# A change to a kernel

A Trainium2 kernel in Tile. Each change is traced through the code before it is run; then its result is given, and at the end why.

## The inputs

From the reference program:

~~~python
D_MODEL = 1024
BATCH = 1
SEQ = 256
DEPTH = 2
HEAD_DIM = 64
A_GROUPS = 4
A_CHUNK = 128
A_GROUP_DIM = 128
A_WIDTH = A_GROUPS * A_GROUP_DIM
B_PATTERNS = ((128, 1), (512, 4), (2048, 16))
B_GROUPS = len(B_PATTERNS)
B_HEADS_PER_GROUP = 4
B_WIDTH = B_GROUPS * B_HEADS_PER_GROUP * HEAD_DIM
B_OUT = B_HEADS_PER_GROUP * HEAD_DIM
B_QBLOCK = 128
C_HEADS = 8
C_WIDTH = C_HEADS * HEAD_DIM
C_QBLOCK = 128
N_BRANCH = 3
SPLIT_A = 2 * A_WIDTH
SPLIT_B = SPLIT_A + 3 * B_WIDTH
SPLIT_C = SPLIT_B + 3 * C_WIDTH
IN_COLS = SPLIT_C + N_BRANCH * D_MODEL
D_FF = 2816
EPS = 1e-6
kernel_name = "hybrid_gated_gmlp_dilated_stickbreaking_block"
_first_inputs = setup_inputs
_narrow_inputs = setup_inputs
~~~

The reference program's inputs, by name, type and shape:

~~~text
x: float32 [1, 256, 1024]
ffn1_pre_g: float32 [2, 1024]
ffn1_wi: float32 [2, 1024, 5632]
ffn1_wo: float32 [2, 2816, 1024]
ffn1_post_g: float32 [2, 1024]
mix_pre_g: float32 [2, 1024]
w_in: float32 [2, 1024, 7936]
a_ln_g: float32 [2, 512]
a_ln_b: float32 [2, 512]
a_ws: float32 [2, 4, 128, 128]
a_bs: float32 [2, 4, 128]
w_pa: float32 [2, 512, 1024]
w_pb: float32 [2, 256, 1024]
w_pc: float32 [2, 512, 1024]
w_o: float32 [2, 1024, 1024]
mix_post_g: float32 [2, 1024]
ffn2_pre_g: float32 [2, 1024]
ffn2_wi: float32 [2, 1024, 5632]
ffn2_wo: float32 [2, 2816, 1024]
ffn2_post_g: float32 [2, 1024]
~~~

## The kernel

This version passes the check below.

~~~python
import numpy as np
import heapq
import concourse.bass as bass
import concourse.tile as tile
from concourse import mybir
from concourse._compat import with_exitstack
from concourse.masks import make_identity
F32 = mybir.dt.float32
F32R = mybir.dt.float32r
AF = mybir.ActivationFunctionType
ALU = mybir.AluOpType
P = 128
DM = 1024
SEQ = 256
DEPTH = 2
DFF = 2816
NT = 2
KD = 8
NCH = DFF // 256
HD = 64
EPS = 1e-6
NEG = -1.0e30
UNITS = 106
NOSYNC = mybir.DependencyInfo(mybir.DependencyClass.NoSync, mybir.DependencyReason.DATA)
HOT = 60
HOT2 = 60
HF = (slice(0, 512), slice(512, 1024))
def f32(ap):
    return ap.bitcast(F32)
class Flag:
    on = False
class Clock:
    def __init__(self):
        self.now, self.ev, self.n, self.busy = 0.0, [], 0, False
    def start(self, co, delay=0.0):
        self.n += 1
        heapq.heappush(self.ev, (self.now + delay, self.n, co))
    def tick(self):
        if self.busy:
            return
        self.busy = True
        while self.ev and self.ev[0][0] <= self.now:
            co = heapq.heappop(self.ev)[2]
            try:
                self.start(co, next(co))
            except StopIteration:
                pass
        self.busy = False
    def pe(self, us):
        self.now += us
        self.tick()
    def until(self, cond):
        while not cond():
            assert self.ev
            self.now = max(self.now, self.ev[0][0])
            self.tick()
@with_exitstack
def trunk(ctx, tc, x, wpk, gains, lnp, wst, bst, consts, out, depth=DEPTH):
    nc = tc.nc
    V, S, G, T = nc.vector, nc.scalar, nc.gpsimd, nc.tensor
    ck = Clock()
    cp = ctx.enter_context(tc.tile_pool(name="cp", bufs=1))
    rp = ctx.enter_context(tc.tile_pool(name="rp", bufs=2))
    sp = ctx.enter_context(tc.tile_pool(name="sp", bufs=4))
    psc = ctx.enter_context(tc.tile_pool(name="psc", bufs=4, space=bass.MemoryType.PSUM))
    pmm = ctx.enter_context(tc.tile_pool(name="pmm", bufs=2, space=bass.MemoryType.PSUM))
    ptr = ctx.enter_context(tc.tile_pool(name="ptr", bufs=2, space=bass.MemoryType.PSUM))
    cnt = [0]
    def nm(s):
        cnt[0] += 1
        return f"{s}_{cnt[0]}"
    def sc_tile(n):
        return psc.tile([P, 512], F32, tag="sc", name=nm(n))
    def tr_tile(n):
        return ptr.tile([P, 512], F32, tag="tr", name=nm(n))
    def w3_tile(n):
        return sp.tile([P, 768], F32, tag="w3", name=nm(n), bufs=4)
    NU = UNITS * depth
    RING = 8
    raws, halves, place = {}, {}, {}
    st_ = {"dma": 0, "pos": 0, "ring": 0, "free": RING}
    def dma_to(n):
        while st_["dma"] < min(n, NU):
            u = st_["dma"]
            t = rp.tile([P, 2048], F32, tag="raw", name=f"raw{u}", bufs=2)
            for q in range(2 if u == 0 else 1):
                c = slice(1024 * q, 1024 * q + 1024) if u == 0 else slice(0, 2048)
                nc.sync.dma_start(t[:, c], wpk[u][:, c])
            raws[u] = t
            st_["dma"] += 1
    def splitter():
        for u in range(NU):
            dma_to(u + 2)
            halves[u] = []
            for q in range(2):
                gate = place.get(u)
                while st_["free"] <= 0 if gate is None else not gate.on:
                    yield 0.2
                    gate = place.get(u)
                if gate is not None:
                    h = sp.tile([P, 1024], F32R, tag="q4", name=f"hi{u}_{q}", bufs=9)
                    lo = sp.tile([P, 1024], F32R, tag="q4", name=f"lo{u}_{q}", bufs=9)
                else:
                    st_["free"] -= 1
                    h = rp.tile([P, 1024], F32R, tag="hi", name=f"hi{u}_{q}", bufs=RING)
                    lo = rp.tile([P, 1024], F32R, tag="lo", name=f"lo{u}_{q}", bufs=RING)
                r = raws[u][:, 1024 * q:1024 * q + 1024]
                S.copy(h, r)
                V.tensor_sub(lo, r, f32(h))
                halves[u].append((h, lo))
                yield 1.2
    def wcols(u, c, n):
        h, lo = halves[u][c // 1024]
        c %= 1024
        return h[:, c:c + n], lo[:, c:c + n]
    def take(n):
        u0 = st_["pos"]
        st_["pos"] += n
        return list(range(u0, u0 + n))
    def have(u, q):
        ck.until(lambda: u in halves and len(halves[u]) > q)
    def release(u):
        if u not in place:
            st_["free"] += 1
    ident = cp.tile([P, P], F32, tag="ident", name="ident")
    make_identity(nc, ident)
    mh = cp.tile([P, 1], F32, tag="mh", name="mh")
    G.memset(mh, -0.5)
    xs = [cp.tile([P, DM], F32, tag=f"x{tt}", name=f"x{tt}") for tt in range(NT)]
    gl = {}
    def gain(i, issue=False):
        if i not in gl and i < 6 * depth:
            t = sp.tile([P, DM], F32, tag="gain", name=f"gain{i}", bufs=2)
            d = (G if i else nc.sync).dma_start(t, gains[i:i + 1, :].broadcast_to([P, DM]))
            gl[i] = t
            if issue:
                return d
        return gl.get(i)
    nc.sync.dma_start(xs[0], x[0:P, :])
    gain(0)
    dma_to(1)
    nc.sync.dma_start(xs[1], x[P:SEQ, :])
    dma_to(2)
    cst = cp.tile([P, 1792], F32, tag="cst", name="cst")
    mB = [cst[:, 768:1152], cst[:, 0:768]]
    nU = cst[:, 1152:1280]
    nO = cst[:, 1280:1408]
    mC = cst[:, 1408:1792]
    hh = cp.tile([P, NT, KD, P], F32R, tag="hh", name="hh")
    hl = cp.tile([P, NT, KD, P], F32R, tag="hl", name="hl")
    hready = [None, None]
    lastpow = [None]
    def rstd_of(s0, s1, mul=1.0):
        r = sp.tile([P, 2], F32, tag="st", name=nm("rs"), bufs=8)
        e = EPS / (mul * mul)
        if s1 is None:
            i = G.tensor_scalar(r[:, 0:1], s0, e, None, op0=ALU.add)
        else:
            i = G.tensor_scalar(r[:, 0:1], s0, s1, e, op0=ALU.add, op1=ALU.add)
        if lastpow[0] is not None:
            tc.add_manual_dep(i.ins, lastpow[0].ins.name, NOSYNC, reason="Pool order")
        lastpow[0] = G.tensor_tensor(r[:, 1:2], r[:, 0:1], mh, op=ALU.pow)
        return r[:, 1:2]
    def hilo(h_out, l_out, src):
        with tc.high_priority(offset=HOT2):
            S.copy(h_out, src)
            V.tensor_sub(l_out, src, f32(h_out))
    def to_T(src, tt, k0, n, h_dst, l_dst):
        tr = tr_tile("tr")
        for k in range(n):
            T.transpose(tr[:, k * P:(k + 1) * P], src[:, k * P:(k + 1) * P], ident)
        ck.pe(0.108 * n)
        v = tr[:, 0:n * P].rearrange("p (k t) -> p k t", t=P)
        hilo(h_dst[:, tt, k0:k0 + n, :], l_dst[:, tt, k0:k0 + n, :], v)
    def prenorm(tt, gi, flag, st=None):
        xn = sp.tile([P, DM], F32, tag="xn", name=nm("xn"), bufs=2)
        st = sp.tile([P, 2], F32, tag="ss", name=nm("ss"), bufs=4)
        for i, h in enumerate(HF):
            with tc.high_priority(offset=HOT):
                S.activation(xn[:, h], xs[tt][:, h], AF.Square, scale=DM ** -0.5, accum_out=st[:, i:i + 1])
            if i == 0:
                yield 1.2
        r = rstd_of(st[:, 0:1], st[:, 1:2])
        yield 1.9
        gn = gain(gi)
        with tc.high_priority(offset=HOT):
            for h in HF:
                V.scalar_tensor_tensor(xn[:, h], xs[tt][:, h], r, gn[:, h], op0=ALU.mult, op1=ALU.mult)
        yield 1.0
        for i, h in enumerate(HF):
            to_T(xn[:, h], tt, 4 * i, 4, hh, hl)
            yield 0.7
        flag.on = True
    def post_sq(acc, yn, st, i, mul):
        with tc.high_priority(offset=HOT):
            S.activation(yn[:, HF[i]], acc[i], AF.Square, scale=DM ** -0.5 / mul, accum_out=st[:, i:i + 1])
    def chain(tt, gi, acc, yn, st, mul, nxt):
        post_sq(acc, yn, st, 1, mul)
        r = rstd_of(st[:, 0:1], st[:, 1:2], mul)
        yield 1.7
        for i, h in enumerate(HF):
            gn = gain(gi)
            with tc.high_priority(offset=HOT):
                V.scalar_tensor_tensor(yn[:, h], acc[i], r, gn[:, h], op0=ALU.mult, op1=ALU.mult)
                V.tensor_add(xs[tt][:, h], xs[tt][:, h], yn[:, h])
            if nxt is None:
                nc.sync.dma_start(out[tt * P:(tt + 1) * P, h], xs[tt][:, h])
            yield 1.2
        if nxt is not None:
            f = Flag()
            hready[tt] = f
            yield from prenorm(tt, nxt, f)
    def mm3(o, ah, al, bh, bl, first, stop, n=512):
        T.matmul(o, ah, bh, start=first, stop=False)
        T.matmul(o, ah, bl, start=False, stop=False)
        T.matmul(o, al, bh, start=False, stop=stop)
        ck.pe(3 * (n / 2400 + 0.003))
    def chunk512(us, tt, rel):
        ck.until(lambda: hready[tt].on)
        ps = pmm.tile([P, 512], F32, tag="mm", name=nm("mm"))
        for k in range(KD):
            u = us[k // 4]
            have(u, k % 4 // 2)
            h, l = wcols(u, (k % 4) * 512, 512)
            mm3(ps, hh[:, tt, k, :], hl[:, tt, k, :], h, l, k == 0, k == KD - 1)
            if rel and k % 2:
                release(u)
        return ps
    def kunit(acc, unit, ah, al, tt, k0, ks, ktot, rel, half_done=None):
        order = [(k, hf) for hf in range(2) for k in range(2)] if half_done else \
                [(k, hf) for k in range(2) for hf in range(2)]
        for i, (k, hf) in enumerate(order):
            have(unit, k)
            h, l = wcols(unit, k * 1024 + hf * 512, 512)
            mm3(acc[hf], ah[:, tt, k0 + k, :], al[:, tt, k0 + k, :], h, l,
                ks + k == 0, ks + k == ktot - 1)
            if half_done and i == 1:
                half_done()
            if rel and (i in (2, 3) if half_done else i % 2):
                release(unit)
    def finish(tt, gi, acc, unit, ah, al, k0, ks, ktot, rel, mul, nxt):
        yn = sp.tile([P, DM], F32, tag="xn", name=nm("yn"), bufs=2)
        st = sp.tile([P, 2], F32, tag="ss", name=nm("ss"), bufs=4)
        kunit(acc, unit, ah, al, tt, k0, ks, ktot, rel, lambda: post_sq(acc, yn, st, 0, mul))
        co = chain(tt, gi, acc, yn, st, mul, nxt)
        ck.start(co, 0.2)
        ck.tick()
    def ffn(gi, nxt, first):
        acc = [None, None]
        gT, gf = {}, {}
        always = Flag()
        always.on = True
        for i in (32, 33):
            place[st_["pos"] + i] = always
        def wi(us, j, tt, rel):
            ps = chunk512(us, tt, rel)
            if tt == 0:
                t = sp.tile([P, 2, NT, 2, P], F32R, tag="t4", name=nm("gT"), bufs=5)
                gT[j] = (t[:, 0], t[:, 1])
            f = gf[j, tt] = Flag()
            def co():
                sg = w3_tile("sg")
                S.activation(sg[:, 0:256], ps[:, 0:256], AF.Silu)
                V.tensor_mul(sg[:, 0:256], ps[:, 256:512], sg[:, 0:256])
                yield 2.0
                to_T(sg, tt, 0, 2, *gT[j])
                yield 1.0
                f.on = True
            c = co()
            ck.start(c, 0.2)
        def wo(unit, j, tt, rel):
            ck.until(lambda: gf[j, tt].on)
            if acc[tt] is None:
                acc[tt] = [sc_tile("acc"), sc_tile("acc")]
            if j == NCH - 1:
                finish(tt, gi + 1, acc[tt], unit, *gT[j], 0, 2 * j, 2 * NCH, rel, 0.5, nxt)
            else:
                kunit(acc[tt], unit, *gT[j], tt, 0, 2 * j, 2 * NCH, rel)
        ua, ub = take(2), take(2)
        order = ((ua, 0, 0), (ua, 0, 1), (ub, 1, 0), (ub, 1, 1)) if first else \
                ((ua, 0, 0), (ub, 1, 0), (ua, 0, 1), (ub, 1, 1))
        for w, j, tt in order:
            wi(w, j, tt, tt == 1)
        for j in range(2, NCH - 1):
            uo = take(1)[0]
            wo(uo, j - 2, 0, False)
            wo(uo, j - 2, 1, True)
            us = take(2)
            wi(us, j, 0, False)
            wi(us, j, 1, True)
        us, uo = take(2), take(3)
        for tt in range(NT):
            wi(us, NCH - 1, tt, tt == 1)
            for i in range(3):
                wo(uo[i], NCH - 3 + i, tt, tt == 1)
    def mixer(l, gi, nxt):
        def big(n):
            return sp.tile([P, 1024], F32, tag="q4", name=nm(n), bufs=9)
        ln = sp.tile([P, 2, 512], F32, tag="t4", name=nm("ln"), bufs=5)
        for i in range(2):
            G.dma_start(ln[:, i, :], lnp[l, i:i + 1, :].broadcast_to([P, 512]))
        ws = sp.tile([P, 4, P], F32, tag="ws", name=nm("ws"), bufs=1)
        G.dma_start(ws, wst[l].rearrange("p (g t) -> p g t", g=4))
        G.affine_select(out=ws, in_=ws, pattern=[[0, 4], [1, P]], compare_op=ALU.is_ge,
                        fill=0.0, base=0, channel_multiplier=-1)
        bs = sp.tile([P, 4], F32, tag="bs", name=nm("bs"), bufs=1)
        G.dma_start(bs, bst[l])
        def yt(n):
            return tuple(sp.tile([P, NT, n, P], F32R, tag="t4", name=nm("yT"), bufs=5) for _ in range(2))
        yT = {"A": yt(4)}
        t = sp.tile([P, 2, NT, 2, P], F32R, tag="t4", name=nm("yT"), bufs=5)
        yT["B"] = (t[:, 0], t[:, 1])
        yT["C"] = yt(4)
        u_ = big("u").rearrange("p (t c) -> p t c", t=2)
        v_ = big("v").rearrange("p (t c) -> p t c", t=2)
        yA = [Flag(), Flag()]
        last_gelu = [None]
        def branchA(tt, ps):
            last_gelu[0] = S.activation(v_[:, tt, :], ps, AF.Gelu_apprx_tanh)
            yield 1.0
            v = v_[:, tt, :]
            st = sp.tile([P, 8], F32, tag="bn", name=nm("bn"), bufs=2)
            V.bn_stats(st[:, 0:6], v)
            V.bn_aggr(st[:, 6:8], st[:, 0:6])
            r = rstd_of(st[:, 7:8], None)
            yield 2.2
            V.tensor_scalar(v, v, st[:, 6:7], r, op0=ALU.subtract, op1=ALU.mult)
            V.tensor_mul(v, v, ln[:, 0, :])
            V.tensor_add(v, v, ln[:, 1, :])
            yield 6.0
            tr = tr_tile("sv")
            for g in range(4):
                T.matmul(tr[:, g * P:(g + 1) * P], ws[:, g, :], v[:, g * P:(g + 1) * P],
                         start=True, stop=True)
            ck.pe(0.87)
            yield 0.2
            for g in range(4):
                sl = slice(g * P, (g + 1) * P)
                V.scalar_tensor_tensor(u_[:, tt, sl], tr[:, sl], bs[:, g:g + 1], u_[:, tt, sl],
                                       op0=ALU.add, op1=ALU.mult)
            yield 3.0
            to_T(u_[:, tt, :], tt, 0, 4, *yT["A"])
            yA[tt].on = True
        ua, ub = take(2), take(2)
        for tt in range(NT):
            ps = chunk512(ua, tt, tt == 1)
            S.activation(u_[:, tt, :], ps, AF.Gelu_apprx_tanh)
            ps = chunk512(ub, tt, tt == 1)
            ck.start(branchA(tt, ps), 0.2)
        def qk(us, qscale):
            t = big("qk").rearrange("p (c t) -> p c t", c=4)
            for half in range(2):
                ps = sc_tile("qk")
                for cb in (2 * half, 2 * half + 1):
                    o = ps[:, (cb % 2) * 256:(cb % 2) * 256 + 256].rearrange("p (t c) -> p t c", t=2)
                    for k in range(KD):
                        have(us[k // 4], k % 4 // 2)
                        h, lo = wcols(us[k // 4], (k % 4) * 512 + cb * P, P)
                        mm3(o, h, lo, hh[:, :, k, :], hl[:, :, k, :], k == 0, k == KD - 1, 256)
                        if cb == 3 and k % 2:
                            release(us[k // 4])
                q = ps.rearrange("p (c t) -> p c t", c=2)
                if half:
                    S.copy(t[:, 2:4, :], q)
                elif qscale == 1.0:
                    V.tensor_copy(t[:, 0:2, :], q)
                else:
                    V.tensor_scalar(t[:, 0:2, :], q, qscale, None, op0=ALU.mult)
            return t
        qkB = [qk(take(2), 1.0) for _ in range(3)]
        ck.until(lambda: last_gelu[0] is not None)
        pre = S.preload_act_table_set("natural_log_exp_and_others")
        tc.add_manual_dep(pre.ins, last_gelu[0].ins.name, NOSYNC, reason="table order")
        vB = sp.tile([P, NT, 768], F32, tag="vB", name=nm("vB"), bufs=1)
        us = take(2)
        for tt in range(NT):
            S.copy(vB[:, tt, 0:512], chunk512(us, tt, tt == 1))
        u = take(1)[0]
        for tt in range(NT):
            ps = pmm.tile([P, 512], F32, tag="mm", name=nm("mmv"))
            for k in range(KD):
                have(u, k // 4)
                h, lo = wcols(u, k * 256, 256)
                mm3(ps[:, 0:256], hh[:, tt, k, :], hl[:, tt, k, :], h, lo, k == 0, k == KD - 1, 256)
                if tt == 1 and k % 4 == 3:
                    release(u)
            S.copy(vB[:, tt, 512:768], ps[:, 0:256])
        acts = []
        def act(*a, **k):
            i = S.activation(*a, **k)
            if not acts:
                tc.add_manual_dep(i.ins, pre.ins.name, NOSYNC, reason="table order")
            acts.append(i)
        doneB, doneC = Flag(), Flag()
        def softmax(scs, tt):
            w = 384 * (tt + 1)
            p = w3_tile("pB")[:, 0:w]
            st = sp.tile([P, 5], F32, tag="stB", name=nm("stB"), bufs=4)
            c = 0
            for i, sc in enumerate(scs):
                n = sc.shape[-1]
                V.tensor_tensor_reduce(out=p[:, c:c + n], in0=sc, in1=mB[tt][:, c:c + n], scale=HD ** -0.5,
                                       scalar=st[:, 0:1] if i else NEG, op0=ALU.add, op1=ALU.max,
                                       accum_out=st[:, i:i + 1])
                c += n
            i = len(scs) - 1
            G.tensor_scalar(st[:, 2:3], st[:, i:i + 1], -1.0, None, op0=ALU.mult)
            yield 0.5 + w * 0.00105
            act(p, p, AF.Exp, bias=st[:, 2:3], accum_out=st[:, 3:4])
            yield 0.5 + w * 0.00085
            V.reciprocal(st[:, 4:5], st[:, 3:4])
            V.tensor_scalar(p, p, st[:, 4:5], None, op0=ALU.mult)
            yield 0.4 + w * 0.0006
            return p
        def transp3(p, step, dst, on_act):
            tr = tr_tile("trB")
            for g in range(3):
                T.transpose(tr[:, g * P:(g + 1) * P], p[:, g * step:g * step + P], ident)
            ck.pe(0.33)
            src = tr[:, 0:384].rearrange("p (g t) -> p g t", g=3)
            if on_act:
                S.copy(dst, src)
            else:
                V.tensor_copy(dst, src)
        def branchB():
            for i in range(4):
                r0, pr = 64 * (i % 2), i // 2
                rs = slice(r0, r0 + 64)
                s0 = tr_tile("s0B")
                for g in range(3):
                    T.matmul(s0[:, g * P:g * P + P], qkB[g][rs, pr, 0:P], qkB[g][rs, 2 + pr, 0:P],
                             start=True, stop=True)
                ck.pe(0.66)
                s1 = [sc_tile("s1B"), sc_tile("s1B")[:, 0:256]]
                for g in range(3):
                    T.matmul(s1[g // 2][:, g % 2 * 256:g % 2 * 256 + 256], qkB[g][rs, pr, P:256], qkB[g][rs, 2 + pr, :],
                             start=True, stop=True)
                ck.pe(1.3)
                p0 = yield from softmax([s0[:, 0:384]], 0)
                pa = w3_tile("paB").rearrange("p (g t) -> p g t", g=3)
                transp3(p0, P, pa[:, :, 0:P], True)
                p1 = yield from softmax(s1, 1)
                pb = w3_tile("pbB")[:, 0:384].rearrange("p (g t) -> p g t", g=3)
                transp3(p1, 256, pa[:, :, P:256], True)
                transp3(p1[:, P:], 256, pb, False)
                yield 1.0
                av = tr_tile("avB")[rs, 0:256]
                for g in range(3):
                    c = (g * 4 + i) * HD
                    T.matmul(av, vB[:, 0, c:c + HD], pa[:, g, :], start=g == 0, stop=False)
                for g in range(3):
                    c = (g * 4 + i) * HD
                    T.matmul(av[:, P:256], vB[:, 1, c:c + HD], pb[:, g, :], start=False, stop=g == 2)
                ck.pe(1.95)
                hilo(yT["B"][0][rs, :, pr, :], yT["B"][1][rs, :, pr, :],
                     av.rearrange("p (t c) -> p t c", t=2))
                yield 1.0
            doneB.on = True
        def branchC():
            for hp in range(4):
                qt, pp = qkC[hp // 2], hp % 2
                zp = [sc_tile("z"), sc_tile("z")]
                for r in range(2):
                    rs = slice(64 * r, 64 * r + 64)
                    T.matmul(zp[r][:, 0:256], qt[rs, 2 + pp, 0:P], qt[rs, pp, :], start=True, stop=True)
                    T.matmul(zp[r][:, 256:384], qt[rs, 2 + pp, P:256], qt[rs, pp, P:256],
                             start=True, stop=True)
                ck.pe(1.3)
                yield 0.2
                z = sp.tile([P, 768], F32, tag="xn", name=nm("zC"), bufs=2).rearrange("p (r c) -> p r c", r=2)
                e = sp.tile([P, 768], F32, tag="xn", name=nm("eC"), bufs=2).rearrange("p (r c) -> p r c", r=2)
                for r in range(2):
                    V.tensor_add(z[:, r, :], zp[r][:, 0:384], mC)
                yield 1.1
                act(e, z, AF.Abs)
                yield 0.8
                act(e, e, AF.Exp, scale=-1.0)
                yield 0.8
                act(e, e, AF.Ln, bias=1.0)
                yield 1.2
                V.scalar_tensor_tensor(e, z, 0.0, e, op0=ALU.max, op1=ALU.add)
                yield 1.2
                cu = [sc_tile("cu"), sc_tile("cu")]
                for r in range(2):
                    T.matmul(cu[r][:, 0:256], nU, e[:, r, 0:256], start=True, stop=False)
                    T.matmul(cu[r][:, P:256], nO, e[:, r, 256:384], start=False, stop=True)
                    T.matmul(cu[r][:, 256:384], nU, e[:, r, 256:384], start=True, stop=True)
                ck.pe(1.74)
                yield 0.2
                for r in range(2):
                    V.tensor_add(z[:, r, :], cu[r][:, 0:384], z[:, r, :])
                yield 1.1
                act(e, z, AF.Exp)
                yield 1.2
                av = tr_tile("avC")
                for r in range(2):
                    rs = slice(64 * r, 64 * r + 64)
                    c = slice((2 * hp + r) * HD, (2 * hp + r + 1) * HD)
                    T.matmul(av[rs, 0:256], vC[:, 0, c], e[:, r, 0:256], start=True, stop=False)
                    T.matmul(av[rs, P:256], vC[:, 1, c], e[:, r, 256:384], start=False, stop=True)
                ck.pe(1.3)
                hilo(yT["C"][0][:, :, hp, :], yT["C"][1][:, :, hp, :],
                     av[:, 0:256].rearrange("p (t c) -> p t c", t=2))
                yield 0.5
            doneC.on = True
        qkC = [qk(take(2), HD ** -0.5) for _ in range(2)]
        ck.start(branchB(), 1.0)
        vC = big("vC").rearrange("p (t c) -> p t c", t=2)
        us = take(2)
        for tt in range(NT):
            S.copy(vC[:, tt, :], chunk512(us, tt, tt == 1))
        ck.start(branchC(), 1.0)
        gt = []
        for c in range(6):
            us = take(2)
            t = big("gate").rearrange("p (t c) -> p t c", t=2)
            for tt in range(NT):
                ps = chunk512(us, tt, tt == 1)
                if tt:
                    S.copy(t[:, tt, :], ps)
                else:
                    V.tensor_copy(t[:, tt, :], ps)
            gt.append(t)
        ck.until(lambda: doneB.on and doneC.on and yA[0].on and yA[1].on)
        for c in range(6):
            i = S.activation(gt[c], gt[c], AF.Sigmoid)
            tc.add_manual_dep(i.ins, acts[-1].ins.name, NOSYNC, reason="table order")
        m = [big("mg"), big("mg")]
        spare = [Flag(), Flag()]
        for i in range(2):
            place[st_["pos"] + 9 + i] = spare[i]
        def mT(tt, f):
            yield 1.4
            for i in range(2):
                to_T(m[tt][:, HF[i]], tt, 4 * i, 4, hh, hl)
                yield 1.2
            f.on = True
            spare[1].on = spare[1].on or tt == 1
        for bi, (b, n) in enumerate((("A", 2), ("B", 1), ("C", 2))):
            us = take(n)
            for tt in range(NT):
                acc = [sc_tile("pj"), sc_tile("pj")]
                def merge(hf):
                    g = gt[2 * bi + hf][:, tt, :]
                    o = m[tt][:, HF[hf]]
                    if bi == 0:
                        V.tensor_mul(o, acc[hf], g)
                    else:
                        V.tensor_mul(g, acc[hf], g)
                        V.tensor_add(o, o, g)
                for j, u in enumerate(us):
                    kunit(acc, u, *yT[b], tt, 2 * j, 2 * j, 2 * n, tt == 1,
                          (lambda: merge(0)) if j == n - 1 else None)
                merge(1)
                if bi == 2:
                    f = Flag()
                    hready[tt] = f
                    ck.start(mT(tt, f), 0.5)
            if bi == 1:
                spare[0].on = True
        us = take(4)
        for tt in range(NT):
            f = hready[tt]
            ck.until(lambda: f.on)
            acc = [sc_tile("wo"), sc_tile("wo")]
            for j in range(3):
                kunit(acc, us[j], hh, hl, tt, 2 * j, 2 * j, KD, tt == 1)
            finish(tt, gi + 1, acc, us[3], hh, hl, 6, 6, KD, tt == 1, 1.0, nxt)
    ck.start(splitter(), 7.0)
    for tt in range(NT):
        hready[tt] = Flag()
        co = prenorm(tt, 0, hready[tt])
        ck.start(co, 4.0 + 6 * tt)
    ck.until(lambda: lastpow[0] is not None)
    first = lastpow[0].ins.name
    for i in (gain(1, True), G.dma_start(cst, consts)):
        tc.add_manual_dep(i.ins, first, NOSYNC, reason="after the first norm")
    for l in range(depth):
        b = 6 * l
        ffn(b, b + 2, l == 0)
        gain(b + 3)
        mixer(l, b + 2, b + 4)
        gain(b + 5)
        ffn(b + 4, b + 6 if l + 1 < depth else None, False)
        if l + 1 < depth:
            gain(b + 7)
    while ck.ev:
        ck.until(lambda: not ck.ev)
def pack(inp):
    units = []
    def put_cols(w):
        for q in range(2):
            units.append(w[512 * q:512 * q + 512].reshape(4, P, 512).transpose(1, 0, 2).reshape(P, 2048))
    def put_rows(w):
        for q in range(w.shape[0] // 256):
            units.append(w[256 * q:256 * q + 256].reshape(2, P, 1024).transpose(1, 0, 2).reshape(P, 2048))
    def ffn(wi, wo):
        def c(j):
            put_cols(np.concatenate([wi[:, 256 * j:256 * j + 256], wi[:, DFF + 256 * j:DFF + 256 * j + 256]], 1))
        def o(j):
            put_rows(wo[256 * j:256 * j + 256])
        c(0)
        c(1)
        for j in range(2, NCH - 1):
            o(j - 2)
            c(j)
        c(NCH - 1)
        for j in range(NCH - 3, NCH):
            o(j)
    for l in range(DEPTH):
        ffn(inp["ffn1_wi"][l], inp["ffn1_wo"][l])
        w = inp["w_in"][l]
        put_cols(w[:, 0:512])
        put_cols(w[:, 512:1024])
        q, k, v = 1024, 1024 + 768, 1024 + 1536
        for g in range(3):
            put_cols(np.concatenate([w[:, q + 256 * g:q + 256 * g + 256], w[:, k + 256 * g:k + 256 * g + 256]], 1))
        put_cols(w[:, v:v + 512])
        units.append(w[:, v + 512:v + 768].reshape(8, P, 256).transpose(1, 0, 2).reshape(P, 2048))
        q, k, v = 3328, 3328 + 512, 3328 + 1024
        for g in range(2):
            put_cols(np.concatenate([w[:, q + 256 * g:q + 256 * g + 256], w[:, k + 256 * g:k + 256 * g + 256]], 1))
        put_cols(w[:, v:v + 512])
        for c in range(6):
            put_cols(w[:, 4864 + 512 * c:4864 + 512 * c + 512])
        put_rows(inp["w_pa"][l])
        put_rows(inp["w_pb"][l])
        put_rows(inp["w_pc"][l])
        put_rows(inp["w_o"][l])
        ffn(inp["ffn2_wi"][l], inp["ffn2_wo"][l])
    assert len(units) == UNITS * DEPTH
    return np.ascontiguousarray(np.stack(units))
def const_block():
    t = np.arange(P)[:, None]
    c = np.zeros((P, 1792), np.float32)
    for tt, o in ((1, 0), (0, 768)):
        n = (tt + 1) * P
        s = np.arange(n)[None, :]
        d = t + tt * P - s
        ok = [(d >= 0) & (d <= 128), (d >= 0) & (d % 4 == 0), (d >= 0) & (d % 16 == 0)]
        c[:, o:o + 3 * n] = np.where(np.concatenate(ok, 1), 0.0, NEG)
    j = np.arange(P)[None, :]
    c[:, 1152:1280] = np.where(t >= j, -1.0, 0.0)
    c[:, 1280:1408] = -1.0
    c[:, 1408:1536] = np.where(t < j, 0.0, NEG)
    c[:, 1664:1792] = c[:, 1408:1536]
    return c
def kernel(**inputs):
    import concourse.bacc as bacc
    from concourse.bass_utils import run_bass_kernel_spmd
    inp = {k: np.asarray(v) for k, v in inputs.items()}
    gains = np.stack([inp[n][l] for l in range(DEPTH) for n in
                      ("ffn1_pre_g", "ffn1_post_g", "mix_pre_g", "mix_post_g", "ffn2_pre_g", "ffn2_post_g")])
    arrays = {
        "x": np.ascontiguousarray(inp["x"].reshape(SEQ, DM)),
        "wpk": pack(inp),
        "gains": np.ascontiguousarray(gains),
        "lnp": np.ascontiguousarray(np.stack([inp["a_ln_g"], inp["a_ln_b"]], 1)),
        "wst": np.ascontiguousarray(inp["a_ws"].transpose(0, 3, 1, 2).reshape(DEPTH, P, 512)),
        "bst": np.ascontiguousarray(inp["a_bs"].transpose(0, 2, 1)),
        "consts": const_block(),
    }
    nc = bacc.Bacc("TRN2", target_bir_lowering=False, num_devices=1)
    args = [nc.dram_tensor(n, a.shape, F32, kind="ExternalInput").ap() for n, a in arrays.items()]
    out = nc.dram_tensor("out", (SEQ, DM), F32, kind="ExternalOutput").ap()
    with tile.TileContext(nc) as tc:
        trunk(tc, *args, out)
    r = run_bass_kernel_spmd(nc, [arrays], core_ids=[0])
    return r.results[0]["out"].reshape(1, SEQ, DM)
~~~

## The check

Each version is built for the chip and then run in the instruction-level simulator with its race detector on. The run must end, and the outputs must be finite and agree with the reference within bounds. A version can fail by a data race, a semaphore race, a deadlock, NaN or inf, wrong values, a read of memory that it has not written, or a refusal by the build. The simulator fills memory that was never written with NaN and refuses most reads of bytes that still belong to an earlier tile. Tile gives a tile its slot at its first write; tiles of one tag take their slots in the order in which the code first writes them, while other ready work may be reordered; a deadlock over slots is found when the kernel is built. The race detector takes semaphore waits and drains, with what follows from them, as order. Queue order serves between TensorE's matmuls and transposes, except in the row-tile case below; on another engine it does not order a compute instruction's write after an earlier compute instruction's read, whatever the distance. It also counts as data races, when nothing orders them, two engines on one PSUM bank and 32-partition quadrant, reads included; two matmuls from different row tiles of one tiling mode into one bank and quadrant; and two Pool instructions in which different Q7 cores both read or both write the same 16 partitions, the cores being counted from each operand's start partition. A wait on an engine's compute instruction covers its earlier compute instructions. Most reads of SBUF or PSUM bytes last written under another tensor's name are refused, padding included.

## Change 1, to the kernel above

~~~diff
--- before.py
+++ after.py
@@ -7,6 +7,7 @@
 from concourse.masks import make_identity
 F32 = mybir.dt.float32
 F32R = mybir.dt.float32r
+BF16 = mybir.dt.bfloat16
 AF = mybir.ActivationFunctionType
 ALU = mybir.AluOpType
 P = 128
@@ -79,13 +80,19 @@
     RING = 8
     raws, halves, place = {}, {}, {}
     st_ = {"dma": 0, "pos": 0, "ring": 0, "free": RING}
+    lastdma = [None]
+    def load(dst, src):
+        i = nc.sync.dma_start(dst, src)
+        if lastdma[0] is not None:
+            tc.add_manual_dep(i.ins, lastdma[0].ins.name, NOSYNC, reason="load order")
+        lastdma[0] = i
     def dma_to(n):
         while st_["dma"] < min(n, NU):
             u = st_["dma"]
             t = rp.tile([P, 2048], F32, tag="raw", name=f"raw{u}", bufs=2)
             for q in range(2 if u == 0 else 1):
                 c = slice(1024 * q, 1024 * q + 1024) if u == 0 else slice(0, 2048)
-                nc.sync.dma_start(t[:, c], wpk[u][:, c])
+                load(t[:, c], wpk[u][:, c])
             raws[u] = t
             st_["dma"] += 1
     def splitter():
@@ -128,30 +135,37 @@
     G.memset(mh, -0.5)
     xs = [cp.tile([P, DM], F32, tag=f"x{tt}", name=f"x{tt}") for tt in range(NT)]
     gl = {}
-    def gain(i, issue=False):
+    def gain(i):
         if i not in gl and i < 6 * depth:
             t = sp.tile([P, DM], F32, tag="gain", name=f"gain{i}", bufs=2)
-            d = (G if i else nc.sync).dma_start(t, gains[i:i + 1, :].broadcast_to([P, DM]))
+            load(t, gains[i:i + 1, :].broadcast_to([P, DM]))
             gl[i] = t
-            if issue:
-                return d
         return gl.get(i)
-    nc.sync.dma_start(xs[0], x[0:P, :])
+    load(xs[0], x[0:P, :])
     gain(0)
     dma_to(1)
-    nc.sync.dma_start(xs[1], x[P:SEQ, :])
+    load(xs[1], x[P:SEQ, :])
     dma_to(2)
-    cst = cp.tile([P, 1792], F32, tag="cst", name="cst")
-    mB = [cst[:, 768:1152], cst[:, 0:768]]
-    nU = cst[:, 1152:1280]
-    nO = cst[:, 1280:1408]
-    mC = cst[:, 1408:1792]
+    mB_ = cp.tile([P, 1152], BF16, tag="mB", name="mB")
+    mB = [mB_[:, 768:1152], mB_[:, 0:768]]
+    uo = cp.tile([P, 256], F32R, tag="uo", name="uo")
+    nU, nO = uo[:, 0:P], uo[:, P:256]
+    mC = cp.tile([P, 384], F32, tag="mC", name="mC")
+    def load_consts():
+        a = w3_tile("cst")
+        load(a, consts[:, 0:768])
+        V.tensor_copy(mB_[:, 0:768], a)
+        a = w3_tile("cst")
+        load(a[:, 0:640], consts[:, 768:1408])
+        V.tensor_copy(mB_[:, 768:1152], a[:, 0:384])
+        V.tensor_copy(uo, a[:, 384:640])
+        load(mC, consts[:, 1408:1792])
     hh = cp.tile([P, NT, KD, P], F32R, tag="hh", name="hh")
     hl = cp.tile([P, NT, KD, P], F32R, tag="hl", name="hl")
     hready = [None, None]
     lastpow = [None]
     def rstd_of(s0, s1, mul=1.0):
-        r = sp.tile([P, 2], F32, tag="st", name=nm("rs"), bufs=8)
+        r = sp.tile([P, 2], F32, tag="st", name=nm("rs"), bufs=4)
         e = EPS / (mul * mul)
         if s1 is None:
             i = G.tensor_scalar(r[:, 0:1], s0, e, None, op0=ALU.add)
@@ -179,9 +193,9 @@
             with tc.high_priority(offset=HOT):
                 S.activation(xn[:, h], xs[tt][:, h], AF.Square, scale=DM ** -0.5, accum_out=st[:, i:i + 1])
             if i == 0:
-                yield 1.2
+                yield 0.6
         r = rstd_of(st[:, 0:1], st[:, 1:2])
-        yield 1.9
+        yield 1.7
         gn = gain(gi)
         with tc.high_priority(offset=HOT):
             for h in HF:
@@ -191,21 +205,22 @@
             to_T(xn[:, h], tt, 4 * i, 4, hh, hl)
             yield 0.7
         flag.on = True
-    def post_sq(acc, yn, st, i, mul):
+    def post_half(acc, yn, st, i, gi, mul):
+        gn = gain(gi)
+        sq = w3_tile("sq")[:, 0:512]
         with tc.high_priority(offset=HOT):
-            S.activation(yn[:, HF[i]], acc[i], AF.Square, scale=DM ** -0.5 / mul, accum_out=st[:, i:i + 1])
+            S.activation(sq, acc[i], AF.Square, scale=DM ** -0.5 / mul, accum_out=st[:, i:i + 1])
+            V.tensor_mul(yn[:, HF[i]], acc[i], gn[:, HF[i]])
     def chain(tt, gi, acc, yn, st, mul, nxt):
-        post_sq(acc, yn, st, 1, mul)
+        post_half(acc, yn, st, 1, gi, mul)
         r = rstd_of(st[:, 0:1], st[:, 1:2], mul)
-        yield 1.7
+        yield 1.5
         for i, h in enumerate(HF):
-            gn = gain(gi)
             with tc.high_priority(offset=HOT):
-                V.scalar_tensor_tensor(yn[:, h], acc[i], r, gn[:, h], op0=ALU.mult, op1=ALU.mult)
-                V.tensor_add(xs[tt][:, h], xs[tt][:, h], yn[:, h])
+                V.scalar_tensor_tensor(xs[tt][:, h], yn[:, h], r, xs[tt][:, h], op0=ALU.mult, op1=ALU.add)
             if nxt is None:
                 nc.sync.dma_start(out[tt * P:(tt + 1) * P, h], xs[tt][:, h])
-            yield 1.2
+        yield 0.7
         if nxt is not None:
             f = Flag()
             hready[tt] = f
@@ -241,7 +256,7 @@
     def finish(tt, gi, acc, unit, ah, al, k0, ks, ktot, rel, mul, nxt):
         yn = sp.tile([P, DM], F32, tag="xn", name=nm("yn"), bufs=2)
         st = sp.tile([P, 2], F32, tag="ss", name=nm("ss"), bufs=4)
-        kunit(acc, unit, ah, al, tt, k0, ks, ktot, rel, lambda: post_sq(acc, yn, st, 0, mul))
+        kunit(acc, unit, ah, al, tt, k0, ks, ktot, rel, lambda: post_half(acc, yn, st, 0, gi, mul))
         co = chain(tt, gi, acc, yn, st, mul, nxt)
         ck.start(co, 0.2)
         ck.tick()
@@ -282,6 +297,11 @@
         for w, j, tt in order:
             wi(w, j, tt, tt == 1)
         for j in range(2, NCH - 1):
+            if j == 3:
+                if first:
+                    load_consts()
+                gain(gi + 1)
+                gain(gi + 2)
             uo = take(1)[0]
             wo(uo, j - 2, 0, False)
             wo(uo, j - 2, 1, True)
@@ -298,13 +318,13 @@
             return sp.tile([P, 1024], F32, tag="q4", name=nm(n), bufs=9)
         ln = sp.tile([P, 2, 512], F32, tag="t4", name=nm("ln"), bufs=5)
         for i in range(2):
-            G.dma_start(ln[:, i, :], lnp[l, i:i + 1, :].broadcast_to([P, 512]))
+            load(ln[:, i, :], lnp[l, i:i + 1, :].broadcast_to([P, 512]))
         ws = sp.tile([P, 4, P], F32, tag="ws", name=nm("ws"), bufs=1)
-        G.dma_start(ws, wst[l].rearrange("p (g t) -> p g t", g=4))
+        load(ws, wst[l].rearrange("p (g t) -> p g t", g=4))
         G.affine_select(out=ws, in_=ws, pattern=[[0, 4], [1, P]], compare_op=ALU.is_ge,
                         fill=0.0, base=0, channel_multiplier=-1)
         bs = sp.tile([P, 4], F32, tag="bs", name=nm("bs"), bufs=1)
-        G.dma_start(bs, bst[l])
+        load(bs, bst[l])
         def yt(n):
             return tuple(sp.tile([P, NT, n, P], F32R, tag="t4", name=nm("yT"), bufs=5) for _ in range(2))
         yT = {"A": yt(4)}
@@ -480,15 +500,22 @@
                 yield 1.2
                 V.scalar_tensor_tensor(e, z, 0.0, e, op0=ALU.max, op1=ALU.add)
                 yield 1.2
-                cu = [sc_tile("cu"), sc_tile("cu")]
-                for r in range(2):
-                    T.matmul(cu[r][:, 0:256], nU, e[:, r, 0:256], start=True, stop=False)
-                    T.matmul(cu[r][:, P:256], nO, e[:, r, 256:384], start=False, stop=True)
-                    T.matmul(cu[r][:, 256:384], nU, e[:, r, 256:384], start=True, stop=True)
-                ck.pe(1.74)
+                sh = sp.tile([P, 2, 384], F32R, tag="sh", name=nm("sh"), bufs=1)
+                sl = sp.tile([P, 2, 384], F32R, tag="sl", name=nm("sl"), bufs=1)
+                hilo(sh, sl, e)
+                yield 1.2
+                cu = [sc_tile("cu").rearrange("p (r t) -> p r t", r=2),
+                      sc_tile("cu")[:, 0:256].rearrange("p (r t) -> p r t", r=2)]
+                T.matmul(cu[0], nU, sh[:, :, 0:256], start=True, stop=False)
+                T.matmul(cu[0], nU, sl[:, :, 0:256], start=False, stop=False)
+                T.matmul(cu[0][:, :, P:256], nO, sh[:, :, 256:384], start=False, stop=False)
+                T.matmul(cu[0][:, :, P:256], nO, sl[:, :, 256:384], start=False, stop=True)
+                T.matmul(cu[1], nU, sh[:, :, 256:384], start=True, stop=False)
+                T.matmul(cu[1], nU, sl[:, :, 256:384], start=False, stop=True)
+                ck.pe(0.87)
                 yield 0.2
-                for r in range(2):
-                    V.tensor_add(z[:, r, :], cu[r][:, 0:384], z[:, r, :])
+                V.tensor_add(z[:, :, 0:256], cu[0], z[:, :, 0:256])
+                V.tensor_add(z[:, :, 256:384], cu[1], z[:, :, 256:384])
                 yield 1.1
                 act(e, z, AF.Exp)
                 yield 1.2
@@ -511,6 +538,8 @@
             S.copy(vC[:, tt, :], chunk512(us, tt, tt == 1))
         ck.start(branchC(), 1.0)
         gt = []
+        gain(gi + 1)
+        gain(gi + 2)
         for c in range(6):
             us = take(2)
             t = big("gate").rearrange("p (t c) -> p t c", t=2)
@@ -571,19 +600,14 @@
         hready[tt] = Flag()
         co = prenorm(tt, 0, hready[tt])
         ck.start(co, 4.0 + 6 * tt)
-    ck.until(lambda: lastpow[0] is not None)
-    first = lastpow[0].ins.name
-    for i in (gain(1, True), G.dma_start(cst, consts)):
-        tc.add_manual_dep(i.ins, first, NOSYNC, reason="after the first norm")
+    warm = tr_tile("warm")
+    for i in range(16):
+        T.matmul(warm[:, 0:P], ident, ident, start=True, stop=True)
     for l in range(depth):
         b = 6 * l
         ffn(b, b + 2, l == 0)
-        gain(b + 3)
         mixer(l, b + 2, b + 4)
-        gain(b + 5)
         ffn(b + 4, b + 6 if l + 1 < depth else None, False)
-        if l + 1 < depth:
-            gain(b + 7)
     while ck.ev:
         ck.until(lambda: not ck.ev)
 def pack(inp):
~~~

### Trace

**Step 1. Diff in order.**
- `BF16` is named. `load()` chains SP DMAs with NoSync edges; raw tiles, gains, xs, ln, ws and bs now use it.
- `gain` drops `issue`, and gains no longer go through Pool.
- `cst` (7168 B) is split into `mB_` bf16 (2304 B), `uo` F32R (1024 B) and `mC` (1536 B). They are filled by `load_consts`, `mB_` and `uo` through two w3 tiles.
- Tag `st` goes from 8 to 4 bufs. Yields in `prenorm` and `chain` shorten.
- `post_half` squares into a w3 scratch and writes `yn = acc*gn`. `chain` then does one `scalar_tensor_tensor` into `xs`.
- Gains load at `j == 3` and before the gate loop.
- `branchC` splits `e` into `sh`/`sl` (3072 B each). `cu[0]` is [P,2,256] and `cu[1]` is [P,2,128].
- Sixteen warm matmuls are added. The old waits on `lastpow` and the late gain calls go.

**Step 2. Does SBUF still fit?** The sum is in bytes per partition, with small tiles padded to 32.
- cp: 512 + 32 + 8192 + 2304 + 1024 + 1536 + 8192 + 8192 = 29984.
- rp: 16384 + 32768 + 32768 = 81920.
- sp: w3 12288, q4 36864, gain 8192, st 128, xn 8192, ss 128, t4 20480, ws 2048, bs 32, bn 64, vB 6144, stB 128, sh and sl 6144; together 100832.
- Total 212736. The Trainium skill's SBUF page gives about 208 KiB usable, so little is left. Small builder constants could eat into that. The printed lines show none that overflows it, so this stays a thin margin.

**Step 3. Can the SP chain block itself?** The edge in `load` fixes trace order on SP. A cycle needs a load whose slot is released only by work that needs a later load.
- Raw: at unit u, `dma_to(u + 2)` loads raw u+1 into the slot of raw u-1, whose two halves the splitter has already traced. Unit 0 finds raws 0 and 1 loaded and unit 1 loads raw 2 over raw 0. At unit 211, `min(n, NU)` stops it.
- ln: tag t4 runs gT0..gT10 and then ln, so ln takes gT6's slot. gT6's readers are `wo` matmuls traced before `mixer` starts.
- ws and bs, one buffer each: layer 1 needs layer 0's readers, which `ck.until(... yA[0].on and yA[1].on)` forces to be traced. No cycle appears.

**Step 4. Gains, two slots.** At the start gain 0 is resident.
- In ffn with gi=0, `j == 3` loads gain 1 into the free slot and gain 2 over gain 0. Both initial prenorms are traced by then, because `chunk512` waits on `hready[tt].on`.
- The mixer with gi=2 loads 3 over 1 and 4 over 2. Gain 1 was last read in `post_half`, and gain 2 in the prenorms that set `hready`.
- The last ffn has gi=10: gain 11 loads, and `gain(12)` fails `i < 6 * depth` and returns None. Nobody reads 12, since `nxt` is None.
- `post_half` receives `gi + 1` from `finish`, and that gain is loaded before its first read.

**Step 5. Constants.** Are they written before they are read, under the right names?
- `mB_[:, 0:768]` takes consts 0:768 (tt=1), and 768:1152 takes the next 384 (tt=0). `uo` takes `a[:, 384:640]`, which is consts 1152:1408: nU then nO. `mC` takes 1408:1792.
- The second w3 tile writes 640 columns, and only those are read.
- Six sg tiles precede at `j == 3`. The two staging tiles reuse sg slots of chunk 1, whose `to_T` is several microseconds back in the trace clock. Even if it came later, it would not depend on these loads.
- ffn's `uo` is local to `ffn`, so it does not rebind the trunk's.
- -1e30 rounded to bf16 still gives exp = 0, and 0 is exact. The reduce takes scores in PSUM and a bf16 SBUF mask, so only one input is PSUM, and its output is F32.

**Step 6. Post-norm values and hazards.** The old form was x + acc·r·g; the new form is (acc·g)·r + x. For mul = 0.5, the scale DM^-0.5/0.5 and `e = EPS/0.25` give r equal to half the inverse RMS, as required.
- Half 0 runs after i=1, when order entries (0,0) and (1,0) have ended acc[0]; acc[1] is another bank.
- The Square on ScalarE and the multiply on VectorE both read one acc bank. The skill's PSUM page counts read against read as a collision. Tile's bank tracker serializes two engines on one bank of a tensor, so they are ordered.
- `sq` is written and never read; its slot frees after the write. The final `xs` update names the same elements as input and output, with no shift.

**Step 7. The cu matmuls.** `cu[0]` has 2×256 = 512 fp32, one 2 KiB bank; `cu[1]` has 256.
- The first matmul with `start=True` covers all 512 columns; `sl` adds to them. nO then adds into columns 128:256 of each r, whose bits are set.
- `cu[1]` starts in its own bank, so its clear does not touch `cu[0]`.
- Against the old code: for r=1, columns 0:256 get nU·e[0:256], 128:256 also get nO·e[256:384], and `cu[1]` gets nU·e[256:384]. These agree.
- Stationary and moving are both F32R. `uo`, `sh` and `sl` are written as F32R by VectorE or ScalarE, and -1 survives rounding. Masked z gives e = 0, so no infinity enters `sh`/`sl`.
- `sh` and `sl` have one buffer each; pair hp=1 waits for hp=0's matmuls, already traced, as does hp=3 for hp=2. `act(e, z, AF.Exp)` overwrites `e` after `hilo` read it, which is a tracked dependency.

**Step 8. `st` with 4 slots.** The fifth r needs the first's VectorE readers. Those depend only on their own pow and older data, not on the fifth. At most the two halves of one stage and a branch overlap, so no loop forms through the Pool order edges.

**Step 9. Changed trace times.** xn has two slots. yn0, xn0, yn1, xn1 keep that order: chain plus prenorm take about 6.4 µs, against about 10 µs of kunits before yn1. The q4 gates depend on flags rather than on these yields. In sc, z is read before cu is written, and s1's readers do not need cu.

**Step 10. Warm matmuls.** `ident` is written by `make_identity`. The tr tile takes one of two slots and is never read, so it frees when they end. All 16 use the full array on TensorE's queue, so no row tile differs.

**Step 11. Weighing.** No ordering, value or legality fault was found. The tightest place is the SBUF total, with little to spare. The riskiest new access is the partial accumulation into `cu[0][:, :, P:256]`, closed by the first matmul with `start=True` over all 512 columns. The forecast is that it passes, with a build refusal over space as the main alternative.

Verdict before the run: it passes the check (chance of passing: 80 in 100).

### Result

The version passed the check.

## Why change 1 passed

A near version deadlocked:

~~~text
DeadlockException: Deadlock detected!
Tile hi38_0_1725 (needed by I-1727, InstTensorCopy from kernel.py::115) is waiting for a slot of tag 'hi' of pool 'rp' (bufs=8); all of that tag's slots are held by hi34_0_1458, hi34_1_1470, hi35_0_1485, hi35_1_1502, hi36_0_1518, hi36_1_1540, hi37_0_1559, hi37_1_1571.
Tile gain3_1589 (needed by I-1590, InstDMACopy from kernel.py::85) is waiting for a slot of tag 'gain' of pool 'sp' (bufs=2); all of that tag's slots are held by gain1_1431, gain2_1509.
If the tiles on a line above must be live at the same time, raise bufs= for their tag or give some of them another tag.
  line 689, in kernel: with tile.TileContext(nc) as tc:
~~~

From that version to this one:

~~~diff
--- before.py
+++ after.py
@@ -298,4 +298,9 @@
             wi(w, j, tt, tt == 1)
         for j in range(2, NCH - 1):
+            if j == 3:
+                if first:
+                    load_consts()
+                gain(gi + 1)
+                gain(gi + 2)
             uo = take(1)[0]
             wo(uo, j - 2, 0, False)
@@ -321,6 +326,4 @@
         bs = sp.tile([P, 4], F32, tag="bs", name=nm("bs"), bufs=1)
         load(bs, bst[l])
-        if l == 0:
-            load_consts()
         def yt(n):
             return tuple(sp.tile([P, NT, n, P], F32R, tag="t4", name=nm("yT"), bufs=5) for _ in range(2))
@@ -536,4 +539,6 @@
         ck.start(branchC(), 1.0)
         gt = []
+        gain(gi + 1)
+        gain(gi + 2)
         for c in range(6):
             us = take(2)
@@ -602,10 +607,6 @@
         b = 6 * l
         ffn(b, b + 2, l == 0)
-        gain(b + 3)
         mixer(l, b + 2, b + 4)
-        gain(b + 5)
         ffn(b + 4, b + 6 if l + 1 < depth else None, False)
-        if l + 1 < depth:
-            gain(b + 7)
     while ck.ev:
         ck.until(lambda: not ck.ev)
~~~

Every `load` is chained on SP in traced order. A load must therefore never wait for a slot whose last reader is traced later and itself needs a later load. That rule follows from `load` and Tile's slot order.

In the near version `gain(b+3)` ran straight after the first `ffn`. `finish` had only started tt=1's chain with `ck.start(co, 0.2)`, so `post_half(..., 1, ...)`, gain 1's last reader, and the tt=1 `prenorm` that reads gain 2 were untraced. The message shows gain3 waiting on gain1 and gain2.

The return path is likely this. `mixer` then traced `load_consts()`, whose w3 tiles come before that `sq` and whose loads follow gain3. `sq`'s Square waits behind them. The `tensor_mul` reading gain 1 follows the Square, because both touch one `acc` bank. hi38 then starves, since the tt=1 matmuls that free unit 34 need that prenorm.

Now gains 1 and 2 load at `j == 3`, and 3 and 4 before the gate loop. By then `chunk512` has passed `ck.until(lambda: hready[tt].on)` for both tiles, so every old gain reader is traced. The constants load with gain 1, in mid-ffn. This settles nothing about the chip.

The trace in hindsight. The forecast was right. Step 4 decided it: it showed each gain's old readers traced before the slot is reused.

Step 5 is false: "Six sg tiles precede at `j == 3`". The last `wi` starts its coroutine at 0.2 and no clock advance follows, so five are traced. The staging tiles follow the slots of chunk 0 tt=1 and chunk 1 tt=0, not both of chunk 1. The sixth sg comes after them.

Step 9 is false: "about 10 µs of kunits before yn1". In `ffn` it is about 5.2 µs of `chunk512` plus 5.2 µs of kunits; in `mixer`, about 7.8 µs of kunits.

Step 2 left builder-reserved space open; the pass settles that the total fits the build.

To carry over. When loads are chained in traced order, check at each load that every reader of the slot it reuses is already traced, including readers inside delayed coroutines, and that none needs a tile filled by a later load in the chain.
